# A change to a kernel

A Trainium2 kernel in raw Bass. Each change is traced through the code before it is run; then its result is given, and at the end why.

## The inputs

From the reference program:

~~~python
D_MODEL = 1024
BATCH = 1
SEQ = 256
DEPTH = 2
GRID_W = 64
CTX_LEN = 256
D_FF = 2816
MIX_W = D_MODEL
A_W = MIX_W // 2
B_W = MIX_W - A_W
GMLP_GROUPS = 4
GMLP_CH = A_W // GMLP_GROUPS
GMLP_CHUNK = 128
HGRN_HEADS = 4
HGRN_K = B_W // HGRN_HEADS
HGRN_V = B_W // HGRN_HEADS
HGRN_CHUNK = 64
IN_W = 2 * A_W + 5 * B_W
N_MOD = 9
EPS = 1e-6
POS_THETA = 10000.0
_first_inputs = first_inputs
_narrow_inputs = first_inputs
HEAD_DIM = 128
BLOCK = 128
NEG_INF = -1e30
RET_HEADS = D_MODEL // 256
RET_DK = 128
RET_DV = 256
RET_CHUNK = 128
RET_THETA = 10000.0
SWA_HEADS = D_MODEL // HEAD_DIM
SWA_KV_HEADS = 2
WINDOW = 128
T5_BUCKETS = 32
T5_MAX_DIST = 128
AX_HEADS = D_MODEL // HEAD_DIM
AX_KV_HEADS = 2
AX_THETA = 10000.0
D_FF_2 = 4 * D_MODEL
N_EVEN = (DEPTH + 1) // 2
N_ODD = DEPTH // 2
RET_Q = RET_HEADS * RET_DK
RET_V = RET_HEADS * RET_DV
SWA_Q = SWA_HEADS * HEAD_DIM
SWA_KV = SWA_KV_HEADS * HEAD_DIM
EVEN_IN = 2 * RET_Q + 2 * RET_V + SWA_Q + 2 * SWA_KV
def setup_inputs(seed=0):
    out = dict(first_inputs(seed))
    for name, value in second_inputs(seed + 1).items():
        if name != "x":
            out[name + "_2"] = value
    return out
def setup_inputs(seed=0):
    import zlib
    import numpy as np
    out = dict(_drawn_inputs(seed))
    spreads = {}
    factors = {'norm_mix_2': 3.181,
     'ret_norm_2': 8.0,
     'swa_q_norm_2': 8.0,
     'swa_k_norm_2': 8.0,
     'swa_sink_2': 8.0,
     't5_table_2': 4.087,
     'ax_q_norm_2': 8.0,
     'ax_k_norm_2': 8.0,
     'norm_mlp_2': 3.478}
    for name, (base, spread) in spreads.items():
        noise = np.random.default_rng([zlib.crc32(name.encode()), seed]).standard_normal(out[name].shape)
        drawn = base * np.exp(spread * noise) if base else spread * noise
        out[name] = __import__('jax').numpy.asarray(drawn.astype(out[name].dtype))
    for name, factor in factors.items():
        out[name] = (out[name] * factor).astype(out[name].dtype)
    return out
~~~

## The kernel

This version passes the check below. Parts that the changes do not touch are left out, as marked.

~~~python
from contextlib import ExitStack
import numpy as np
import concourse.bass as bass
from concourse import mybir
from concourse.alu_op_type import AluOpType as ALU
F32 = mybir.dt.float32
F32R = mybir.dt.float32r
U8 = mybir.dt.uint8
ACT = mybir.ActivationFunctionType
AXX = mybir.AxisListType.X
P = 128
D = 1024
KB = D // P
NL = 256
# ... lines 15 to 17 left out
SLOT = KB * 256
EPS = 1e-6
NEG = -1.0e30
TINY = 1.0e-19
LEVELS = 7
# ... lines 23 to 33 stand in the diff
    _at += _n
PRM_N = _at
def plan_slots():
    plan, slot, unit, ada = [], 0, 0, ADA_START
    def phase(kind, slots, units, rate=0, **more):
        nonlocal slot, unit, ada
        plan.append(dict(kind=kind, slot=slot, slots=slots, unit=unit, units=units, ada=ada, rate=rate, **more))
        slot += slots
        unit += units
        ada += min(rate * slots, ADA_UNITS - ada)
    norm = 0
    def do_norm(**more):
        nonlocal norm
        plan.append(dict(kind="norm", index=norm, slot=slot, unit=unit, ada=ada, **more))
        norm += 1
    def ffn(l, which, rate, tokens):
        do_norm(gain=("g_ffn1", "g_ffn2")[which], layer=l, mods=(0 + 6 * which, 1 + 6 * which), tokens=tokens,
                first=(l == 0 and which == 0))
        for t, nb in enumerate(THIRDS):
            if l + which == 0 and t:
                plan.append(dict(kind=("", "setup_loads", "setup")[t]))
            phase("ffn_up", nb, nb, rate, tokens=tokens, blocks=nb, layer=l, third=t)
            if t == 0:
                plan.append(dict(kind="gate", layer=l, mod=2 + 6 * which, half=True, ada=ada))
            phase("down", 4, 4, rate, tokens=tokens, kin=nb, gate=2 + 6 * which, layer=l, per=1, first=(t == 0))
    for l in range(2):
        both, lat = 512, (512 if l == 0 else 256)
# ... lines 61 to 63 left out
        plan.append(dict(kind="mixer", layer=l, unit=unit))
        plan.append(dict(kind="gate", layer=l, mod=5, half=False, ada=ada))
# ... lines 66 to 72 left out
        plan.append(dict(kind="even" if l == 0 else "odd", slot=slot, unit=unit))
# ... lines 74 to 78 left out
    for this, after in zip(plan, plan[1:] + [dict(kind=None)]):
# ... lines 80 to 137 left out
class Tally:
    def __init__(self, eng):
        self.eng, self.n, self.squares = eng, {}, 0
    def at(self, sem):
        return self.n.get(id(sem), 0)
    def skip(self, sem, by=1):
        self.n[id(sem)] = self.at(sem) + by
    def take(self, sem, by=1):
        self.skip(sem, by)
        self.eng.wait_ge(sem, self.at(sem))
def build(nc, T):
    ctx = ExitStack()
    with ctx:
        base = [nc.sbuf_base + (-nc.sbuf_base) % 64]
        def place(name, shape, dt=F32, at=None):
            size = int(np.prod(shape[1:])) * (1 if dt == U8 else 4)
            if at is None:
                at = base[0]
                base[0] += size + (-size) % 32
                assert base[0] <= nc.sbuf_usable_end, (name, base[0])
            return nc.alloc_sbuf_tensor_at(name, shape, dt, offset=at)
        def room(nbytes):
            at = base[0]
            base[0] += nbytes
            assert base[0] <= nc.sbuf_usable_end, base[0]
            return at
        def sem(name):
            return ctx.enter_context(nc.semaphore(name))
        X = place("X", [P, KB, 512])
        aH, aG, aZ, aT = room(32768), room(32768), room(57344), room(8192)
        HH = place("HH", [P, KB, 512], F32R, aH)
        HL = place("HL", [P, KB, 512], F32R, aH + 16384)
        GH = place("GH", [P, KB, 512], F32R, aG)
        GL = place("GL", [P, KB, 512], F32R, aG + 16384)
# ... lines 172 to 191 stand in the diff
        BS = place("BS", [P, 4, P])
# ... lines 193 to 196 left out
        LG = place("LG", [P, 3, 8])
# ... lines 198 to 204 stand in the diff
        BREL = place("BREL", [8, 512], F32, aZ + 15424)
        Ztm = place("Ztm", [P, 4, 4, 512], F32, aZ)
        Zfm = place("Zfm", [P, 3, 4, 512], F32, aZ + 32768)
        assert 32768 + 24576 == 57344
        V, I = Ztm[:, 0], Ztm[:, 3]
        KK = Ztm[:, 1:3]
        U, Q, OG = Zfm[:, 0], Zfm[:, 1], Zfm[:, 2]
        LF = [place("LF0", [P, 4, 512], F32, aZ), place("LF1", [P, 4, 512], F32, aZ + 32768)]
        GHI = place("GHI", [P, 2, 4, 512], F32R, aH)
        GLO = place("GLO", [P, 2, 4, 512], F32R, aH + 16384)
        E = [place("E0", [P, 8, P], F32, aZ), place("E1", [P, 8, P], F32, aZ + 4096)]
        KF = place("KF", [P, 2, 4, P], F32, aZ + 32768)
        KS = place("KS", [P, 4, P], F32, aZ + 32768 + 4096)
        KE = [place("KE0", [P, 4, P], F32, aZ + 32768 + 4096), place("KE1", [P, 4, P], F32, aZ + 32768 + 6144)]
        DIAG = place("DIAG", [P, 4, 512], F32, aZ)
        T8 = place("T8", [P, 4, 512], F32, aT)
# ... lines 221 to 227 stand in the diff
        VA = Z2[:, 8:16, :].rearrange("p (b c) t -> p b (c t)", b=2)
        DK = place("DK", [P, 4, 512], F32, aZ + 36864)
        TB = place("TB", [P, HEADS, 384], F32, aZ + 36864 + 8192)
# ... lines 231 to 237 left out
        TAB = place("TAB", [P, 2048], F32, aM)
# ... lines 239 to 245 stand in the diff
        w_landed = [sem("w_landed0"), sem("w_landed1")]
# ... lines 247 to 254 stand in the diff
        t5_ready, brel_mm, brel_ready = sem("t5_ready"), sem("brel_mm"), sem("brel_ready")
        bias_stored, bias_landed = sem("bias_stored"), sem("bias_landed")
        x_ready = sem("x_ready")
        sq_ready, sq_used = sem("sq_ready"), sem("sq_used")
        var_ready, std_ready = sem("var_ready"), sem("std_ready")
        t_ready, hh_ready, h_ready = sem("t_ready"), sem("hh_ready"), sem("h_ready")
        gh_ready, gl_ready = sem("gh_ready"), sem("gl_ready")
        dve_chain, act_chain = sem("dve_chain"), sem("act_chain")
        dve_to_act, act_to_dve = sem("dve_to_act"), sem("act_to_dve")
        dve_to_pe, act_to_pe = sem("dve_to_pe"), sem("act_to_pe")
        pe_to_dve, pe_to_act = sem("pe_to_dve"), sem("pe_to_act")
        ws_landed, lb_landed, tab_landed = sem("ws_landed"), sem("lb_landed"), sem("tab_landed")
        bc_landed, out_done = sem("bc_landed"), sem("out_done")
        arg_ready, exp_ready = sem("arg_ready"), sem("exp_ready")
        lr_ready, lr_used = sem("lr_ready"), sem("lr_used")
        ps_ready, kt_ready, kf_ready = sem("ps_ready"), sem("kt_ready"), sem("kf_ready")
        o_ready, o_read = sem("o_ready"), sem("o_read")
        ke_ready, u_ready, state_ready = sem("ke_ready"), sem("u_ready"), sem("state_ready")
        mods_read = sem("mods_read")
        gate_made, gate_read = sem("gate_made"), sem("gate_read")
# ... lines 275 to 287 left out
        def cols(ap, m):
# ... lines 289 to 301 stand in the diff
            if ph["kind"] == "in_even":
                return 2 if 4 <= i < 8 or i == 17 else 0
            return 2 if ph["kind"] == "in_odd" and i == 5 else 0
        CHAIN = [(0, 2, 3, False), (1, 3, 2, False), (0, 3, 0, True), (1, 2, 1, True), (0, 0, 1, True), (1, 1, 0, True)]
# ... lines 306 to 318 stand in the diff
            first_ada(1)
            sp.dma_start(X[:, :, NL:2 * NL], T["ctx"].rearrange("(k p) t -> p k t", p=P)).then_inc(x_landed, 16)
            for i in range(2, 7):
# ... lines 322 to 329 stand in the diff
                sp.dma_start(HOT[:], T["c_hot"]).then_inc(hot_landed, 16)
                sp.dma_start(T5[0:32, :], T["t5"]).then_inc(hot_landed, 16)
                stage(0)
            def stage(l):
                sp.dma_start(WS[:], T["ws"][l]).then_inc(ws_landed, 16)
                sp.dma_start(BS[:], T["bs"][l].partition_broadcast(P).rearrange("p (g t) -> p g t", g=4))\
                    .then_inc(ws_landed, 16)
            def tables(ph):
                for p in range(2):
# ... lines 339 to 344 stand in the diff
            def bounds(ph):
                sp.wait_ge(mm_done, ph["slot"])
# ... lines 347 to 356 stand in the diff
                if "slots" in ph:
                    def body(it, ph=ph, first=False):
                        for j in range(2):
                            slot = it * 2 + (ph["slot"] + j)
                            if not first:
                                sp.wait_ge(lo_ready, slot * 2 + 2)
                                weight_load(slot, j)
                            if ph["kind"] == "in_even" and it == 2 and j == 0:
# ... lines 365 to 372 stand in the diff
                if ph["kind"] == "gate" and ph["layer"] == 0 and ph["mod"] == 8:
                    sp.wait_ge(gate_made, 1)
                    stage(1)
            sp.wait_ge(bank_read[0], END_UNIT + BANK_CREDIT)
            sp.wait_ge(bank_read[1], END_UNIT + BANK_CREDIT)
            sp.dma_start(T["out"].rearrange("(k p) t -> p k t", p=P), X[:, :, 0:NL]).then_inc(out_done, 16)
            sp.wait_ge(out_done, 16)
        @block.tensor
        def _(pe):
# ... lines 382 to 385 left out
                return pe.matmul(out, a_lo, b_hi, start=False, stop=stop)
# ... lines 387 to 402 stand in the diff
                    if each is not None:
# ... lines 404 to 423 left out
            def column_sums(out, start=True, stop=True, N=512):
                n.take(sq_ready)
                buf = S2[:, n.squares % 2, 0:N]
                n.squares += 1
                pe.matmul(out, ones, buf, start=start, stop=stop).then_inc(sq_used, 1)
            def norm(ph):
                N = ph["tokens"]
                early = 0 if ph["first"] or ph.get("after_final") else 6
                if ph["first"]:
                    first_rows(0)
                for kb in range(early, KB):
# ... lines 435 to 447 stand in the diff
            def weights_phase(ph, normed, before):
                kind, N = ph["kind"], ph["tokens"]
                hbase = n.at(h_ready)
                loop = kind not in ("w_in", "in_even", "in_odd")
# ... lines 452 to 454 left out
                g_step = 2 if before in ("even", "odd") else 1
                gbase = n.at(gl_ready) - g_blocks // g_step
# ... lines 457 to 459 left out
                def body(it):
                    for j in range(2):
# ... lines 462 to 473 left out
                            mm = fm_slot(slot, j, j, N, lambda kb: HH[:, kb, 0:N], lambda kb: HL[:, kb, 0:N], each=each)
# ... lines 475 to 481 stand in the diff
                    for v in range(2):
# ... lines 483 to 494 left out
                if kind == "ffn_up":
                    n.skip(gl_ready, ph["blocks"])
                if kind == "mlp_up":
                    n.skip(gl_ready, 16)
# ... lines 499 to 501 left out
            def spatial_gate(ph, i):
# ... lines 503 to 507 left out
                for g in ((0, 1, 2) if i == 4 else (3,)):
# ... lines 509 to 513 left out
                    mm.then_inc(pe_to_dve, 1)
            def mixer(ph):
# ... lines 516 to 607 left out
                for h in range(4):
                    n.take(sq_ready)
                    buf = S2[:, n.squares % 2, :]
                    n.squares += 1
                    for tb in range(tbs):
                        at = 2 * (tbs * h + tb)
                        mm = pe.matmul(bank(0)[:, at:at + 2], buf[:, P * tb:P * tb + P], ones[:, 0:2], start=True, stop=True)
                    mm.then_inc(sq_used, 1)
                for h in range(4):
                    n.take(dve_to_pe)
                    pe.matmul(bank(1 + h)[:, 0:N], ones, DIAG[:, h, 0:N], start=True, stop=True).then_inc(pe_to_dve, 1)
                n.skip(gl_ready, 8)
            def rotate(mat, blocks):
                for i in range(blocks // 2):
# ... lines 622 to 627 stand in the diff
                    for s in range(2):
                        mm = pe.matmul(bank(4 + h)[:, NL * s:NL * s + NL], Z2[:, 4 + h, P * s:P * s + P], Z2[:, h, :],
                                       start=True, stop=True)
                    mm.then_inc(pe_to_dve, 1)
                for h in range(4):
                    n.take(dve_to_pe)
# ... lines 634 to 645 left out
                n.skip(gl_ready, 4)
            def attention(ph):
# ... lines 648 to 650 left out
                for i in range(4):
                    n.take(sq_ready)
                    buf = S2[:, n.squares % 2, :]
# ... lines 654 to 662 left out
                for h in range(HEADS):
# ... lines 664 to 666 left out
                    if h % 4 == 3:
                        mm.then_inc(pe_to_dve, 1)
                for h in range(HEADS):
                    if h % 4 == 0:
                        n.take(dve_to_pe)
                    if h >= 4:
                        n.take(kf_ready)
                    for jb in range(2):
                        for b in range(2):
                            mm = pe.transpose(bank(h % 4)[:, NL * jb + P * b:NL * jb + P * b + P],
                                              SB_[:, h, b, P * jb:P * jb + P], ident)
# ... lines 678 to 686 left out
                n.skip(gl_ready, 4)
# ... lines 688 to 715 stand in the diff
                    norm(ph)
# ... lines 717 to 727 left out
                elif kind == "setup":
# ... lines 729 to 735 stand in the diff
                    if normed:
                        n.skip(h_ready, KB)
        @block.scalar
        def _(act):
# ... lines 740 to 754 left out
            def square(dst_n, src):
                if n.squares >= 2:
                    act.wait_ge(sq_used, n.squares - 1)
                act.activation(S2[:, n.squares % 2, 0:dst_n], src, ACT.Square).then_inc(sq_ready, 1)
# ... lines 759 to 762 left out
            def norm(ph):
                N = ph["tokens"]
# ... lines 765 to 787 left out
            def ffn_up(ph):
                N = ph["tokens"]
                u0 = ph["unit"] + BANK_CREDIT
                def body(it):
                    after_slot(ph, it, 0, 2)
                    act.wait_ge(bank_read[1], it * 2 + u0)
                    for m in range(2):
                        act.activation(S2[:, m, 0:N], bank(m)[:, 0:N], ACT.Silu).then_inc(bank_read[0], 1)
# ... lines 796 to 800 left out
            def mlp_up(ph):
                before = n.at(dve_to_act)
                def body(it):
                    for j in range(2):
                        after_slot(ph, it, j, 2)
                        c = slice(256 * j, 256 * j + 256)
                        for m in range(2):
                            act.wait_ge(dve_to_act, it * 4 + (before + 2 * j + m - 3))
                            act.activation(S2[:, m, c], bank(2 * j + m)[:, 0:NL], ACT.Relu).then_inc(bank_read[j], 1)
                        for m in range(2):
                            act.wait_ge(dve_to_act, it * 4 + (before + 1 + 2 * j + m))
# ... lines 812 to 830 left out
            def w_in(ph):
# ... lines 832 to 958 left out
            def attention(ph):
# ... lines 960 to 972 left out
                for half in range(2):
                    n.take(dve_to_act)
                    if even:
                        c = slice(8 * half, 8 * half + 8)
                        act.activation(SM[:, 2, c], SM[:, 2, c], ACT.Exp)
                    for i in range(8 * half, 8 * half + 8):
# ... lines 979 to 994 left out
            def setup(ph):
                act.wait_ge(sums_landed, 16)
                act.activation(MC[:], SUMS[:, 0:2048].rearrange("p (d v t) -> p d v t", d=2, v=8), ACT.Copy)
                act.activation(MEND[:], SUMS[:, 2048:2304].rearrange("p (d t) -> p d t", d=2), ACT.Copy)
# ... lines 999 to 1007 stand in the diff
                if ph["kind"] in handlers:
# ... lines 1009 to 1015 left out
        def _(dve):
# ... lines 1017 to 1020 left out
            def split_lo(slot, j):
                for h in range(2):
                    dve.wait_ge(hi_ready, slot * 2 + (h + 1))
                    dve.tensor_tensor(WL[:, j, 4 * h:4 * h + 4, :], RAW[:, j, 4 * h:4 * h + 4, :],
                                      WH[:, j, 4 * h:4 * h + 4, :].bitcast(F32), ALU.subtract).then_inc(lo_ready, 1)
            def after_slot(ph, it, s, body_slots):
                slot0 = ph["slot"] + s
# ... lines 1028 to 1041 stand in the diff
                    link(dve.tensor_scalar(MODS[:, ph["mod"]], MODS[:, ph["mod"]], 0.5, None, ALU.mult))
                dve.engine_nop().then_inc(mods_read, 1)
                n.skip(mods_read)
            def inverse_rms(src, dst, width, signal, ready):
                dve.tensor_scalar(dst, src, 1.0 / width, EPS, ALU.mult, ALU.add).then_inc(signal, 1)
                n.take(ready)
                link(dve.reciprocal(dst, dst))
            def norm(ph):
# ... lines 1050 to 1056 stand in the diff
                    dve.tensor_tensor(MT[:], v, b, ALU.add).then_inc(mods_read, 1)
                    n.take(mods_read)
                    g = PRM[ph["gain"]] + KB * l
                    link(dve.scalar_tensor_tensor(MODS[:, mods[1]], MT[:], 1.0, cols(PR[:, g:g + KB], 2), ALU.add, ALU.mult))
                if mods and not ph["first"]:
                    modulations()
# ... lines 1063 to 1075 stand in the diff
                    for kb in range(KB):
                        ins = dve.scalar_tensor_tensor(X[:, kb, 0:N], X[:, kb, 0:N], PR[:, g + kb:g + kb + 1],
# ... lines 1078 to 1081 left out
                hbase = n.at(h_ready)
                dve.wait_ge(gl_ready, n.at(gl_ready))
                if hbase:
                    dve.wait_ge(h_ready, hbase)
                def scaled(kb):
                    if kb >= 2:
                        dve.wait_ge(h_ready, hbase + kb - 1)
                    for s, t in streams(N):
                        if mods:
                            a = MODS[:, mods[1], kb, s:s + 1]
                        else:
                            g = PRM[ph["gain"]] + KB * l + kb
                            a = PR[:, g:g + 1]
# ... lines 1095 to 1110 left out
                n.skip(h_ready, KB)
# ... lines 1112 to 1118 left out
            def ffn_up(ph):
                N = ph["tokens"]
# ... lines 1121 to 1126 stand in the diff
                    for m in range(2):
                        dve.wait_ge(bank_read[0], it * 2 + (u0 + m + 1))
# ... lines 1129 to 1135 left out
                n.skip(gh_ready, ph["slots"])
                n.skip(gl_ready, ph["slots"])
            def mlp_up(ph):
                u0, g0, l0 = ph["unit"] + BANK_CREDIT, n.at(gh_ready), n.at(gl_ready)
# ... lines 1140 to 1152 left out
                n.skip(gh_ready, 2 * ph["slots"])
                n.skip(gl_ready, 2 * ph["slots"])
            def down(ph):
                N, per = ph["tokens"], ph["per"]
                def body(it):
# ... lines 1158 to 1163 stand in the diff
                                x = blk(X, it * 4 + (2 * v + m), t)
                                if ph["gate"] is None:
                                    ins = dve.tensor_tensor(x, bank(2 * v + m)[:, t], x, ALU.add)
                                else:
                                    a = MODS[:, ph["gate"], bass.ds(it * 4 + (2 * v + m), 1), s:s + 1]\
# ... lines 1169 to 1171 left out
                repeat(dve, 2, body, ph is not PLAN[-1])
            def splits_only(ph):
# ... lines 1174 to 1179 stand in the diff
                    dve.wait_ge(bank_read[p], ph["unit"] + BANK_CREDIT)
            def prepare(ph, i):
                l, N = ph["layer"], ph["tokens"]
                tbs = N // P
                if i == 2:
# ... lines 1185 to 1191 left out
                    dve.tensor_tensor(v3, v3, cols(vs, P), ALU.mult).then_inc(dve_to_pe, 1)
                if i in (5, 6):
# ... lines 1194 to 1196 left out
                    for g in ((0, 1) if i == 5 else (2, 3)):
                        n.take(pe_to_dve)
                        t = T2[:, g % 2, 0:N]
                        gg = PRM["g_gmlp"] + 4 * l + g
                        link(dve.scalar_tensor_tensor(t.rearrange("p (b t) -> p b t", b=tbs),
                                                      bank(4 + g % 3)[:, 0:N].rearrange("p (b t) -> p b t", b=tbs),
                                                      PR[:, gg:gg + 1], bc(BS[:, g, :], tbs), ALU.mult, ALU.add))
# ... lines 1204 to 1256 left out
            def mixer(ph):
# ... lines 1258 to 1261 left out
                for d in range(2):
                    n.take(act_to_dve)
                    rest(GLO[:, d], LF[d][:], GHI[:, d]).then_inc(dve_to_pe, 1)
# ... lines 1265 to 1325 left out
                def k_copy(used):
# ... lines 1327 to 1329 left out
                    if used:
                        dve.wait_ge(lr_used, n.at(lr_used) + 2)
# ... lines 1332 to 1337 left out
                dve.wait_ge(lr_used, n.at(lr_used) + 2)
# ... lines 1339 to 1346 left out
                for h in range(4):
                    dve.tensor_tensor(DIAG[:, h, 0:N].rearrange("p (b t) -> p b t", b=tbs), bc(ident, tbs),
                                      cols(VS[:, tbs * h:tbs * h + tbs], P), ALU.mult).then_inc(dve_to_pe, 1)
                def head(h):
                    n.take(pe_to_dve)
                    if h >= 2:
                        dve.wait_ge(gl_ready, n.at(gl_ready))
                    t = T2[:, h % 2, 0:N]
                    gg = PRM["g_hgrn"] + 4 * l + h
                    link(dve.scalar_tensor_tensor(t, Q[:, h, 0:N], PR[:, gg:gg + 1], bank(1 + h)[:, 0:N], ALU.mult, ALU.mult))
                    dve.tensor_tensor(t, t, OG[:, h, 0:N], ALU.mult).then_inc(dve_to_act, 1)
                def lower(h):
                    n.take(gh_ready)
                    rest(GL[:, 4 + h, 0:N], T2[:, h % 2, 0:N], GH[:, 4 + h, 0:N]).then_inc(gl_ready, 1)
                    n.skip(gl_ready)
# ... lines 1362 to 1366 left out
                dve.wait_ge(gl_ready, n.at(gl_ready))
            def rope(blocks, rot, c, s):
                n.take(pe_to_dve)
                z = Z2[:, 0:blocks, :]
                dve.tensor_tensor(rot[:], PSA[:, 0:blocks // 2, :].rearrange("p a (b t) -> p (a b) t", b=2),
                                  bc(TAB[:, s:s + NL], blocks), ALU.mult)
# ... lines 1373 to 1379 stand in the diff
                    link(dve.tensor_scalar(DK[:, h, :], TAB[:, 1024:1536], LG[:, 2, h:h + 1], None, ALU.mult))
# ... lines 1381 to 1385 left out
                for h in range(4):
                    n.take(pe_to_dve)
                    dve.scalar_tensor_tensor(RP[:, h, :], bank(4 + h), float(P) ** -0.5, DK[:, h, :], ALU.mult, ALU.mult)\
                        .then_inc(dve_to_pe, 1)
# ... lines 1390 to 1392 left out
                sums = PSA[:, 4:6, :].rearrange("p a t -> p (a t)")
                dve.tensor_scalar(rrs, sums, 1.0 / (2 * P), EPS, ALU.mult, ALU.add).then_inc(dve_to_act, 1)
                n.skip(act_to_dve)
            def finish_retention():
                rrs = RRS[:].rearrange("p h t -> p (h t)")
                link(dve.reciprocal(rrs, rrs))
                for b in range(KB):
                    g = PRM["g_ret"] + b
                    ins = dve.scalar_tensor_tensor(RY[:, b, :], RY[:, b, :], PR[:, g:g + 1], RRS[:, b // 2, :],
# ... lines 1402 to 1411 left out
            def attention(ph):
# ... lines 1413 to 1425 left out
                dve.engine_nop().then_inc(dve_to_pe, 1)
# ... lines 1427 to 1456 left out
                for half in range(2):
# ... lines 1458 to 1462 left out
                    dve.tensor_tensor(s16[:, c, :], s16[:, c, :], cols(SM[:, 4, c], NL), ALU.mult).then_inc(dve_to_pe, 1)
# ... lines 1464 to 1490 left out
def kernel(**inputs):
# ... lines 1492 to 1519 left out
    for l in range(2):
        stream += ffn(a["ffn1_w1"][l], a["ffn1_w3"][l], a["ffn1_w2"][l])
        w = a["w_in"][l]
# ... lines 1523 to 1527 left out
    for l in range(2):
# ... lines 1529 to 1532 left out
        for h in range(2):
            stream += whole(a["w_mlp_up_2"][l][:, 2 * D * h:2 * D * h + 2 * D])
# ... lines 1535 to 1552 stand in the diff
        "decay": a["ret_decay_logit_2"].reshape(8), "sink": a["swa_sink_2"].reshape(8), "t5": a["t5_table_2"],
        **shape_constants(),
    }
    arrays = {f"in_{k}": np.ascontiguousarray(v) for k, v in arrays.items()}
    nc = bacc.Bacc("TRN2", target_bir_lowering=False, num_devices=1, dynamic_dma_scratch_size=1024)
    T = {k[3:]: nc.dram_tensor(k, v.shape, mybir.dt.from_np(v.dtype), kind="ExternalInput").ap() for k, v in arrays.items()}
    T["out"] = nc.dram_tensor("out_0", (D, NL), F32, kind="ExternalOutput").ap()
    build(nc, T)
    r = run_bass_kernel_spmd(nc, [arrays], core_ids=[0])
    return r.results[0]["out_0"].T.reshape(1, NL, D)
~~~

## The check

Each version is built for the chip and then run in the instruction-level simulator with its race detector on. The run must end, and the outputs must be finite and agree with the reference within bounds. A version can fail by a data race, a semaphore race, a deadlock, NaN or inf, wrong values, a read of memory that it has not written, or a refusal by the build. The simulator fills memory that was never written with NaN and refuses most reads of bytes that still belong to an earlier tile.

## Change 1, to the kernel above

~~~diff
--- before.py
+++ after.py
@@ -23,11 +23,12 @@
 ADA_START = 16
 ADA_PER_LAYER = 72
 ADA_UNITS = 2 * ADA_PER_LAYER
+ADA_HELD = 128
 MLPB = 32
 HEADS = 8
 PRM = {}
 _at = 0
-for _name, _n in (("cond", 16), ("b_ada", 144), ("g_ffn1", 16), ("g_mix", 16), ("g_ffn2", 16), ("g_final", 8),
+for _name, _n in (("sel", 2), ("b_ada", 144), ("g_ffn1", 16), ("g_mix", 16), ("g_ffn2", 16), ("g_final", 8),
                   ("g_mix2", 16), ("g_mlp2", 16), ("g_gmlp", 8), ("g_hgrn", 8), ("g_ret", 8),
                   ("g_swa", 2), ("g_ax", 2)):
     PRM[_name] = _at
@@ -172,20 +173,20 @@
         RAW = place("RAW", [P, 2, KB, 256])
         WH = place("WH", [P, 2, KB, 256], F32R)
         WL = place("WL", [P, 2, KB, 256], F32R)
-        ADA = place("ADA", [P, 2, KB, P])
+        ADA = place("ADA", [P, KB, 256])
         RSTD = place("RSTD", [P, 512])
         S2 = place("S2", [P, 2, 512], F32, aT)
         T2 = place("T2", [P, 2, 512], F32, aT + 4096)
-        ROWS = place("ROWS", [2, 2, 512], F32, aT + 4096)
         POS = place("POS", [P, 4 * 68], F32, aT)
         aM = room(9216)
         MC = place("MC", [P, 2, 8, P], F32R, aM)
         MEND = place("MEND", [P, 2, P], F32R, aM + 8192)
         MASK = place("MASK", [P, 8, P], U8)
-        SMALL = place("SMALL", [P, 4, P])
+        aSmall = room(2048)
+        SMALL = place("SMALL", [P, 4, P], F32, aSmall)
         ident, ones, rot_ret, rot_ax = (SMALL[:, i, :] for i in range(4))
         PR = place("PR", [P, PRM_N])
-        SC = place("SC", [P, KB, 2])
+        SC = place("SC", [P, KB, 32], F32, aSmall + 1024)
         MODS = place("MODS", [P, 9, KB, 2])
         MT = place("MT", [P, KB, 2])
         WS = place("WS", [P, 4, P])
@@ -198,7 +199,7 @@
         SM = place("SM", [P, 5, 16])
         QS = place("QS", [P, 16])
         GAIN = place("GAIN", [P, 1])
-        Zada = place("Zada", [P, 14, KB, P], F32, aZ)
+        Zada = place("Zada", [P, 7, KB, 256], F32, aZ)
         SUMS = place("SUMS", [P, 26 * P], F32, aZ)
         HOT = place("HOT", [33, 512], F32, aZ + 13312)
         T5 = place("T5", [33, 8], F32, aZ + 15360)
@@ -221,7 +222,9 @@
         PS = place("PS", [P, 4, P], F32, aZ + 32768 + 6144)
         LK = place("LK", [P, LEVELS, P], F32, aT)
         RQ = place("RQ", [P, LEVELS, P], F32, aT + 3584)
-        QHAT = place("QHAT", [P, 2, 2, P])
+        aQhat = room(2048)
+        QHAT = place("QHAT", [P, 2, 2, P], F32, aQhat)
+        ROWS = place("ROWS", [P, 2, 256], F32, aQhat)
         STATE = [place("ST0", [P, 4, 4, P], F32, aG + 8192), place("ST1", [P, 4, 4, P], F32, aG + 16384 + 8192)]
         LB = [place("LBA", [P, 2, 2, 512], F32, aG + 8192), place("LBB", [P, 2, 2, 512], F32, aG + 16384 + 8192)]
         Z2 = place("Z2", [P, 36, NL], F32, aZ)
@@ -239,7 +242,8 @@
         G2H = GH[:, :, :].rearrange("p a (b t) -> p (a b) t", b=2)
         G2L = GL[:, :, :].rearrange("p a (b t) -> p (a b) t", b=2)
         PSA = ctx.enter_context(nc.psum_tensor("PSA", [P, 8, 512], F32))
-        MODP = PSA[:, 7, 0:2 * ADA_UNITS]
+        MODP = PSA[:, 7, 0:2 * ADA_HELD]
+        ADAR = PSA[:, 7, 256:512]
         def bank(i):
             return PSA[:, i, :]
         scratch = nc.dram_tensor("scratch_bias", (HEADS, P * 513), F32, kind="Internal")
@@ -247,8 +251,8 @@
         hi_ready, lo_ready = sem("hi_ready"), sem("lo_ready")
         mm_done = sem("mm_done")
         bank_read = [sem("bank_read0"), sem("bank_read1")]
-        ada_landed = [sem("ada_landed0"), sem("ada_landed1")]
-        zada_landed, ada_done = [sem(f"zada_landed{i}") for i in range(7)], sem("ada_done")
+        ada_landed, zada_landed = sem("ada_landed"), [sem(f"zada_landed{i}") for i in range(7)]
+        ada_used, rows_copied, ada_done = sem("ada_used"), sem("rows_copied"), sem("ada_done")
         par_landed, sums_landed, x_landed = sem("par_landed"), sem("sums_landed"), sem("x_landed")
         hot_landed = sem("hot_landed")
         cond_ready = sem("cond_ready")
@@ -289,13 +293,10 @@
             return ap.unsqueeze(2).to_broadcast([P, ap.shape[-1], m])
         def blk(ap3, i, sl):
             return ap3[:, bass.ds(i, 1), sl].rearrange("p a f -> p (a f)")
-        def ada_count(ph, it):
-            return 0 if ph["kind"] == "w_in" and ph["ada"] + 2 * it + 1 >= ADA_UNITS else ph["rate"]
-        def ada_at(ph, it, j, k):
-            return it * (2 * ph["rate"]) + (ph["ada"] + j * ph["rate"] + k)
-        def ada_turn(ph, j, k):
-            u = ph["ada"] + j * ph["rate"] + k
-            return u % 2, (u - 14) // 2
+        def has_ada(ph, it):
+            return bool(ph["rate"]) and not (ph["kind"] == "w_in" and ph["ada"] + 2 * it + 1 >= ADA_UNITS)
+        def ada_group(ph, it):
+            return it + ph["ada"] // 2
         def token_major(ph, i):
             if ph["kind"] == "w_in":
                 return {0: 4 if ph["layer"] == 0 else 2, 2: 4, 3: 4, 4: 4}.get(i // 2, 0)
@@ -306,13 +307,13 @@
         @block.sync
         def _(sp):
             sp.dma_start(PR[:], T["params"]).then_inc(par_landed, 16)
-            sp.dma_start(SMALL[:], T["c_small"].rearrange("p (a f) -> p a f", a=4)).then_inc(par_landed, 16)
+            sp.dma_start(SMALL[:, 0:2], T["c_small"][:, 0:2 * P].rearrange("p (a f) -> p a f", a=2)).then_inc(par_landed, 16)
+            sp.dma_start(SC[:], T["cond"].rearrange("p (k s) -> p k s", k=KB)).then_inc(par_landed, 16)
             def weight_load(slot, j):
                 sp.dma_start(RAW[:, j], T["weights"][bass.ds(slot, 1)].rearrange("u p f -> p (u f)")
                              .rearrange("p (k c) -> p k c", k=KB)).then_inc(w_landed[j], 16)
             def first_ada(i):
-                sp.dma_start(Zada[:, 2 * i:2 * i + 2], T["w_ada"][2 * i:2 * i + 2].rearrange("u p f -> p u f")
-                             .rearrange("p u (k c) -> p u k c", k=KB)).then_inc(zada_landed[i], 16)
+                sp.dma_start(Zada[:, i], T["w_ada"][i].rearrange("p (k c) -> p k c", k=KB)).then_inc(zada_landed[i], 16)
             first_ada(0)
             sp.dma_start(POS[:], T["c_pos"]).then_inc(x_landed, 16)
             sp.dma_start(X[:, :, 0:NL], T["x"].rearrange("(k p) t -> p k t", p=P)).then_inc(x_landed, 16)
@@ -322,8 +323,7 @@
                 first_ada(i)
                 if i > 4:
                     weight_load(i - 5, i - 5)
-            for u in (14, 15):
-                sp.dma_start(ADA[:, u % 2], T["w_ada"][u].rearrange("p (k c) -> p k c", k=KB)).then_inc(ada_landed[u % 2], 16)
+            sp.dma_start(ADA[:], T["w_ada"][7].rearrange("p (k c) -> p k c", k=KB)).then_inc(ada_landed, 16)
             def setup_loads():
                 sp.wait_ge(t5_ready, 1)
                 sp.dma_start(SUMS[:], T["c_sums"]).then_inc(sums_landed, 16)
@@ -339,6 +339,7 @@
                     sp.wait_ge(bank_read[p], ph["unit"] + BANK_CREDIT)
                 sp.wait_ge(bias_stored, 16)
                 sp.dma_start(TAB[:], T["c_tables"]).then_inc(tab_landed, 16)
+                sp.dma_start(SMALL[:, 2:4], T["c_small"][:, 2 * P:4 * P].rearrange("p (a f) -> p a f", a=2)).then_inc(tab_landed, 16)
                 sp.dma_start(TB[:], bass.AP(scratch, 127, [[512, P], [513 * P, HEADS], [1, 384]])).then_inc(bias_landed, 16)
                 sp.dma_start(SINK8[:], T["sink"].partition_broadcast(P)).then_inc(bc_landed, 16)
                 sp.dma_start(LG[:, 0, :], T["decay"].partition_broadcast(P)).then_inc(bc_landed, 16)
@@ -347,10 +348,10 @@
                 for d in range(2):
                     for r in range(2):
                         sp.dma_start(LB[0][:, d, r, :], T["lb"][d, r].partition_broadcast(P)).then_inc(lb_landed, 16)
-            def ada_load(u, buf):
-                sp.wait_ge(ada_done, u - 1)
-                sp.dma_start(ADA[:, buf], T["w_ada"][bass.ds(u, 1)].rearrange("u p f -> p (u f)")
-                             .rearrange("p (k c) -> p k c", k=KB)).then_inc(ada_landed[buf], 16)
+            def ada_load(g):
+                sp.wait_ge(ada_used, g)
+                sp.dma_start(ADA[:], T["w_ada"][bass.ds(g, 1)].rearrange("u p f -> p (u f)")
+                             .rearrange("p (k c) -> p k c", k=KB)).then_inc(ada_landed, 16)
             for ph in PLAN:
                 if ph["kind"] == "setup_loads":
                     setup_loads()
@@ -365,8 +366,8 @@
                                 tables(ph)
                             if ph["kind"] == "w_in" and ph["layer"] == 1 and it == 1 and j == 1:
                                 bounds(ph)
-                            for k in range(ada_count(ph, it)):
-                                ada_load(ada_at(ph, it, j, k), ada_turn(ph, j, k)[0])
+                        if has_ada(ph, it):
+                            ada_load(ada_group(ph, it))
                     if ph["slot"] == 0:
                         body(0, first=True)
                     repeat(sp, ph["slots"] // 2, body, loop=ph["kind"] not in ("w_in", "in_even"), first=int(ph["slot"] == 0))
@@ -387,16 +388,23 @@
             def slot_half(slot, kb):
                 if kb % 4 == 0:
                     pe.wait_ge(lo_ready, slot * 2 + (LO_CREDIT + 1 + kb // 4))
-            def ada_unit(u, buf, src):
+            def ada_rows(out, src):
                 for kb in range(KB):
-                    mm = pe.matmul(MODP[:, bass.ds(u * 2, 2)], src[:, buf, kb, :], SC[:, kb, :],
-                                   start=(kb == 0), stop=(kb == KB - 1))
+                    q = kb % 4
+                    mm = pe.matmul(out[32 * q:32 * q + 32, :], SC[:, kb, :], src[:, kb, :], start=(kb < 4), stop=(kb >= 4))
+                mm.then_inc(ada_used, 1)
+            def ada_columns(col, buf):
+                for c in range(2):
+                    mm = pe.matmul(MODP[:, bass.ds(col + 2 * c, 2)], ROWS[:, buf, P * c:P * c + P], sel,
+                                   start=True, stop=True)
                 mm.then_inc(ada_done, 1)
-            def ada_units(ph, it, j):
-                for k in range(ada_count(ph, it)):
-                    buf, before = ada_turn(ph, j, k)
-                    pe.wait_ge(ada_landed[buf], it * (16 * ph["rate"]) + 16 * (before + 1))
-                    ada_unit(ada_at(ph, it, j, k), buf, ADA)
+            def ada_turn(ph, it):
+                pe.wait_ge(mods_read, n.at(mods_read))
+                pe.wait_ge(ada_landed, it * 16 + 16 * (ph["ada"] // 2 - 6))
+                ada_rows(ADAR, ADA)
+            def ada_finish(ph, it):
+                pe.wait_ge(rows_copied, it + (ph["ada"] // 2 + 1))
+                ada_columns(it * 4 + 2 * (ph["ada"] % ADA_HELD), 0)
             def fm_slot(slot, par, j, N, src_hi, src_lo, nk=KB, start=True, stop=True, each=None):
                 for kb in range(nk):
                     slot_half(slot, kb)
@@ -435,13 +443,11 @@
                     column_sums(bank(4)[:, 0:N], kb == 0, kb == KB - 1, N)
                 if ph.get("mods"):
                     if ph["first"]:
-                        first_rows(1)
-                        for g in range(2, 4):
-                            first_columns(g - 2)
+                        for g in range(1, 8):
                             first_rows(g)
-                        first_columns(2)
-                        first_columns(3)
-                    n.take(mods_read)
+                            first_columns(g - 1)
+                        first_columns(7)
+                    n.skip(mods_read)
             def unit_sums(ph, u):
                 for kb in (2 * u, 2 * u + 1):
                     column_sums(bank(4)[:, 0:ph["tokens"]], kb == 0, False, ph["tokens"])
@@ -475,7 +481,8 @@
                         mm.then_inc(mm_done, 1)
                         if ph["squares"] and 2 * it + j:
                             unit_sums(ph, 2 * it + j - 1)
-                        ada_units(ph, it, j)
+                        if has_ada(ph, it):
+                            (ada_finish if j else ada_turn)(ph, it)
                         if kind == "w_in":
                             spatial_gate(ph, jj)
                 def body_of_two_slot_units(it):
@@ -622,6 +629,7 @@
                     mm = pe.matmul(bank(i), mat, Z2[:, 2 * i:2 * i + 2, :], start=True, stop=True)
                 mm.then_inc(pe_to_dve, 1)
             def retention(ph):
+                pe.wait_ge(tab_landed, 32)
                 rotate(rot_ret, 8)
                 n.take(dve_to_pe)
                 for h in range(4):
@@ -688,28 +696,19 @@
             def first_rows(g):
                 if g == 0:
                     pe.wait_ge(cond_ready, 1)
-                out = bank(5 + g % 2)[0:2, :]
-                for half in range(2):
-                    u = 4 * g + 2 * half
-                    if u < 14:
-                        pe.wait_ge(zada_landed[u // 2], 16)
-                        src = Zada[:, u:u + 2]
-                    else:
-                        for b in range(2):
-                            pe.wait_ge(ada_landed[b], 16)
-                        src = ADA[:, 0:2]
-                    for kb in range(KB):
-                        mm = pe.matmul(out[:, 256 * half:256 * half + 256], SC[:, kb, :], src[:, :, kb, :],
-                                       start=(kb == 0), stop=(kb == KB - 1))
-                mm.then_inc(pe_to_dve, 1)
+                if g >= 2:
+                    pe.wait_ge(rows_copied, g - 1)
+                if g < 7:
+                    pe.wait_ge(zada_landed[g], 16)
+                else:
+                    pe.wait_ge(ada_landed, 16)
+                ada_rows(bank(5 + g % 2)[:, 0:256], Zada[:, g] if g < 7 else ADA)
             def first_columns(g):
-                n.take(dve_to_pe)
-                for c in range(4):
-                    u = 4 * g + c
-                    pe.matmul(MODP[:, 2 * u:2 * u + 2], ROWS[:, g % 2, P * c:P * c + P], ident[0:2, 0:2],
-                              start=True, stop=True).then_inc(ada_done, 1)
+                pe.wait_ge(rows_copied, g + 1)
+                ada_columns(4 * g, g % 2)
             n.skip(gl_ready, GL_CREDIT)
-            pe.wait_ge(par_landed, 32)
+            sel = PR[:, PRM["sel"]:PRM["sel"] + 2]
+            pe.wait_ge(par_landed, 48)
             for i, ph in enumerate(PLAN):
                 kind = ph["kind"]
                 if kind == "norm":
@@ -729,7 +728,10 @@
                     pe.wait_ge(hot_landed, 32)
                     pe.matmul(bank(4)[0:8, :], T5[:], HOT[:], start=True, stop=True).then_inc(brel_mm, 1)
                 elif kind == "gate":
-                    n.take(mods_read)
+                    if ph["half"]:
+                        n.skip(mods_read)
+                    else:
+                        n.take(mods_read)
                 else:
                     normed = PLAN[i - 1]["kind"] == "norm"
                     weights_phase(ph, normed, PLAN[i - 2 if PLAN[i - 1]["kind"] == "gate" else i - 1]["kind"])
@@ -999,9 +1001,8 @@
                 act.wait_ge(brel_ready, 1)
                 act.dma_start(scratch.ap().rearrange("h (r x) -> h r x", r=P)[:, :, 0:512],
                               BREL[:].unsqueeze(1).to_broadcast([HEADS, P, 512])).then_inc(bias_stored, 16)
-            act.wait_ge(par_landed, 32)
-            act.activation(SC[:], PR[:, PRM["cond"]:PRM["cond"] + 16].rearrange("p (k s) -> p k s", k=KB), ACT.Silu)\
-                .then_inc(cond_ready, 1)
+            act.wait_ge(par_landed, 48)
+            act.activation(SC[:], SC[:], ACT.Silu).then_inc(cond_ready, 1)
             handlers = {"norm": norm, "ffn_up": ffn_up, "mlp_up": mlp_up, "down": down, "w_in": w_in, "in_even": in_proj,
                         "in_odd": in_proj, "mixer": mixer, "setup": setup}
             for ph in PLAN:
@@ -1028,14 +1029,20 @@
                 if ph is PLAN[-1] and slot0 + body_slots * it + 2 >= SLOTS:
                     return
                 split_lo(it * body_slots + (slot0 + 2), slot0 % 2)
+            def rows_copy(ph, it):
+                if has_ada(ph, it):
+                    g = ada_group(ph, it)
+                    dve.wait_ge(ada_used, g + 1)
+                    dve.tensor_copy(ROWS[:, 0, :], ADAR).then_inc(rows_copied, 1)
             def rest(out, value, hi):
                 return dve.tensor_tensor(out, value, hi.bitcast(F32), ALU.subtract)
             def modulation(l, mod):
                 u = ADA_PER_LAYER * l + KB * mod
-                return (MODP[:, 2 * u:2 * u + 2 * KB].rearrange("p (k s) -> p k s", k=KB),
+                held = u % ADA_HELD
+                return (MODP[:, 2 * held:2 * held + 2 * KB].rearrange("p (k s) -> p k s", k=KB),
                         cols(PR[:, PRM["b_ada"] + u:PRM["b_ada"] + u + KB], 2))
             def gate(ph):
-                dve.wait_ge(ada_done, ph["ada"])
+                dve.wait_ge(ada_done, ph["ada"] // 2)
                 v, b = modulation(ph["layer"], ph["mod"])
                 link(dve.tensor_tensor(MODS[:, ph["mod"]], v, b, ALU.add))
                 if ph["half"]:
@@ -1050,7 +1057,7 @@
                 N, l = ph["tokens"], ph.get("layer", 0)
                 mods = ph.get("mods")
                 def modulations():
-                    dve.wait_ge(ada_done, ph["ada"])
+                    dve.wait_ge(ada_done, ph["ada"] // 2)
                     v, b = modulation(l, mods[0])
                     dve.tensor_tensor(MODS[:, mods[0]], v, b, ALU.add)
                     v, b = modulation(l, mods[1])
@@ -1063,13 +1070,13 @@
                 n.take(sq_used, KB)
                 inverse_rms(bank(4)[:, 0:N], RSTD[:, 0:N], D, var_ready, std_ready)
                 if ph["first"]:
-                    for g in range(4):
-                        n.take(pe_to_dve)
+                    for g in range(8):
+                        dve.wait_ge(ada_used, g + 1)
                         if g >= 2:
-                            dve.wait_ge(ada_done, 4 * (g - 1))
-                        dve.tensor_copy(ROWS[:, g % 2, :], bank(5 + g % 2)[0:2, :]).then_inc(dve_to_pe, 1)
-                        if g < 2:
-                            split_lo(g, g)
+                            dve.wait_ge(ada_done, g - 1)
+                        dve.tensor_copy(ROWS[:, g % 2, :], bank(5 + g % 2)[:, 0:256]).then_inc(rows_copied, 1)
+                        if g in (3, 7):
+                            split_lo(g // 4, g // 4)
                     modulations()
                 if ph.get("final"):
                     g = PRM["g_final"]
@@ -1121,6 +1128,7 @@
                 u0, g0, l0 = ph["unit"] + BANK_CREDIT, n.at(gh_ready), n.at(gl_ready)
                 def body(it):
                     after_slot(ph, it, 0, 2)
+                    rows_copy(ph, it)
                     after_slot(ph, it, 1, 2)
                     dve.wait_ge(gl_ready, it * 2 + l0)
                     dve.wait_ge(mm_done, it * 2 + (ph["slot"] + 2))
@@ -1158,6 +1166,8 @@
                     for v in range(2):
                         for s in range(per):
                             after_slot(ph, it, per * v + s, 2 * per)
+                        if v == 0:
+                            rows_copy(ph, it)
                         dve.wait_ge(mm_done, it * (2 * per) + (ph["slot"] + per * v + per))
                         for m in range(2):
                             for s, t in streams(N):
@@ -1174,6 +1184,8 @@
                 for i in range(ph["slots"]):
                     after_slot(ph, i // 2, i % 2, 2)
                     if ph["kind"] == "w_in":
+                        if i % 2 == 0:
+                            rows_copy(ph, i // 2)
                         prepare(ph, i)
             def read_out(ph):
                 for p in range(2):
@@ -1373,7 +1385,7 @@
                 link(dve.tensor_tensor(z, z, bc(TAB[:, c:c + NL], blocks), ALU.mult))
                 dve.tensor_tensor(z, z, rot[:], ALU.add).then_inc(dve_to_pe, 1)
             def retention(ph):
-                dve.wait_ge(tab_landed, 16)
+                dve.wait_ge(tab_landed, 32)
                 n.take(act_to_dve)
                 link(dve.scalar_tensor_tensor(LG[:, 2, :], LG[:, 0, :], 0.0, LG[:, 1, :], ALU.min, ALU.subtract))
                 for h in range(4):
@@ -1535,18 +1547,20 @@
             stream += deep(a["w_mlp_down_2"][l][2 * D * h:2 * D * h + 2 * D])
     weights = np.concatenate(stream)
     assert weights.shape[0] == SLOTS
-    w_ada = a["w_ada"].reshape(2, KB, P, ADA_PER_LAYER, P).transpose(0, 3, 2, 1, 4).reshape(ADA_UNITS, P, KB * P)
+    w_ada = a["w_ada"].reshape(2, KB, P, ADA_PER_LAYER // 2, 256).transpose(0, 3, 2, 1, 4).reshape(ADA_UNITS // 2, P, SLOT)
     def feat(v):
         return v.reshape(-1, P).T
-    cond = np.stack([a["c"][0], a["c_ctx"]], axis=1).reshape(KB, P, 2).transpose(1, 0, 2).reshape(P, 16)
+    cond = np.zeros((P, KB, 32), np.float32)
+    cond[:, :, 0:2] = np.stack([a["c"][0], a["c_ctx"]], axis=1).reshape(KB, P, 2).transpose(1, 0, 2)
+    sel = (np.arange(P)[:, None] % 32 == np.arange(2)).astype(np.float32)
     params = np.concatenate(
-        [cond, feat(a["b_ada"]), feat(a["norm_ffn1_g"]), feat(a["norm_mix_g"]), feat(a["norm_ffn2_g"]),
+        [sel, feat(a["b_ada"]), feat(a["norm_ffn1_g"]), feat(a["norm_mix_g"]), feat(a["norm_ffn2_g"]),
          feat(a["norm_final_g"]), feat(a["norm_mix_2"]), feat(a["norm_mlp_2"]), feat(a["gmlp_norm_g"]),
          feat(a["hgrn_norm_g"]), feat(a["ret_norm_2"]), feat(a["swa_q_norm_2"]), feat(a["swa_k_norm_2"]),
          feat(a["ax_q_norm_2"]), feat(a["ax_k_norm_2"])], axis=1)
     assert params.shape == (P, PRM_N)
     arrays = {
-        "weights": weights, "w_ada": w_ada, "params": params,
+        "weights": weights, "w_ada": w_ada, "params": params, "cond": cond.reshape(P, KB * 32),
         "x": a["x"][0].T, "ctx": a["ctx"][0].T,
         "ws": a["gmlp_ws"].transpose(0, 3, 1, 2), "bs": a["gmlp_bs"].reshape(2, 512),
         "lb": np.stack([a["hgrn_lb_fwd"], a["hgrn_lb_bwd"]]),
~~~

### Trace

1. The hunks in order.
- Constants: `ADA_HELD = 128`; parameter `cond` (16) becomes `sel` (2).
- Buffers: `ADA` becomes [P, KB, 256]; `ROWS` becomes [P, 2, 256] over `QHAT`; `SC` becomes [P, KB, 32] over `SMALL[:, 2:4]`; `Zada` becomes [P, 7, KB, 256].
- PSUM bank 7: `MODP` in columns 0:256, `ADAR` in 256:512.
- Semaphores: one `ada_landed`, new `ada_used` and `rows_copied`; `ada_done` counts groups.
- Helpers `has_ada`, `ada_group`.
- SP: `cond` load, `par_landed` 48, late load of the rotations, `tab_landed` 32, `ada_load(g)`.
- PE: `ada_rows`, `ada_columns`, `ada_turn`, `ada_finish`, `first_rows`, `first_columns`, and `mods_read` skipped instead of taken.
- ACT: Silu in place. DVE: `rows_copy`, group counts, the first norm's copies.
- Host: `w_ada` by 256 columns, padded `cond`, `sel`.

2. Sizes. `ADA` was 2·8·128·4 = 8192 bytes and is now 8·256·4 = 8192. `Zada` is 7·8·256·4 = 57344, exactly aZ. `SC` is 1024 bytes in the upper half of 2048. `ROWS` is 2048 bytes, as is `QHAT`. `PR` shrinks. No growth. The host array is (72, P, 2048), matching the `(k c)` split.

3. Arithmetic of `ada_rows`. For q = 0, kb 0 starts and kb 4 accumulates into partitions 0:32; q = 3 takes kb 3 and 7 into 96:128. Does one start wipe another's sum? The Trainium skill's PSUM page makes the zero region bank × quadrant, and each group has its own quadrant. Starts in bank 7 also clear the bits of `MODP`, but not its data, and each `MODP` column pair is a single complete matmul. `SC` columns 2..31 are host zeros and Silu(0) = 0, so all 128 rows are written and finite. `sel[p, s]` is one where p % 32 == s, so the second matmul sums the four quadrants. The values come out right.

4. First norm. PE runs rows 0, sums, rows 1, columns 0, rows 2, columns 1, up to columns 7. DVE copy g waits for `ada_used` g+1; copy 2 waits for `ada_done` 1, which columns 0 gives after `rows_copied` 1. PE rows 2 waits for `rows_copied` 1, freeing bank 5. Last trip: rows 7 waits for `rows_copied` 6 and `ada_landed` 16; copy 7 waits for `ada_done` 6; columns 7 waits for `rows_copied` 8. Banks 5 and 6 alternate, so a DVE copy never meets a PE write in its bank. There is no cycle. The removed `pe_to_dve` takes and `dve_to_pe` takes go together with their increments on both sides, so the tallies agree. `split_lo(0,0)` and `(1,1)` remain, at g = 3 and 7.

5. Steady state. Group 8 starts at `ada` = 16: `ada_load(8)` waits for `ada_used` 8, met after rows 7; PE waits for 16·(8−6) = 32; DVE waits for `ada_used` 9; `ada_finish` waits for `rows_copied` 9. Next trip: group 9, landed 48, copied 10. Gate mod 2 waits for `ada_done` = ada//2, the number of groups before it. Is the earlier `ROWS[:, 0]` still being read when copy g+1 writes? `ada_used` for g+1 comes after columns g on PE, and the TensorE page states that matmuls complete in program order. Closed.

6. Is the rate always 1? One group per two slots needs it. The unchanged cut-off `ph["ada"] + 2 * it + 1` already steps two units per trip, which fits rate 1; the calls themselves are left out.

7. Deadlock among SP, PE and DVE? SP loads slots 2it and 2it+1, then blocks in `ada_load` on the previous turn, which needs only earlier slots. DVE reaches `rows_copy` after splitting slot 2it+2; that load comes after `ada_load(it)`, which does not need copy it. PE waits in `ada_finish` only after slot 2it+1, and DVE's copy does not depend on that slot. In w_in, `spatial_gate(5)` follows `ada_finish`, and DVE copies at i = 4 before `prepare(5)`. No cycle appears.

8. Bank 7 collisions. After `ada_turn` PE does not touch bank 7 until `ada_finish`, which waits for the copy. A DVE modulation read is followed by its `mods_read` increment, and `ada_turn` waits for the tally. The skips in norm and half gates only postpone the wait. When no turn follows, as with mod 8 of layer 1, later PE phases wait on `bank_read`, raised by DVE after its gate. Closed.

9. Does the wrap of `MODP` split a phase? The column is `it * 4 + 2 * (ph["ada"] % ADA_HELD)`; a phase starting below 128 and crossing it would ask for columns 256 and up, outside `MODP`. An ffn takes 22 + 12 = 34 units and w_in takes 14. If the mixer's output projection carries the default rate 0, layer 1 begins at 16 + 34 + 14 + 34 = 98. With thirds 8, 8, 6 it goes 106, 110, 118, 122, 128, so a phase ends exactly at 128, the next at 132, and w_in takes the last 12. With rate 1 there, layer 1 would begin at 102 and the third up phase would run 126..132, crossing. Those calls are left out. `phase` defaults rate to 0, and the same call in layer 1 comes after the units end, which favours 0 but does not prove it. Mods 7 and 8 of layer 1 land on held 0..15, whose first contents were read in layer 0.

10. Aliases. `SMALL[:, 2:4]` is loaded in `tables`, after `bank_read` past all ada phases, so `SC` is dead. PE now waits for `tab_landed` 32 before `rot_ret`; DVE also waits for 32, the full count of two DMAs. `QHAT` in a mixer is written after PE work that follows the last `ada_finish` of w_in; the next `ROWS` write waits for an `ada_used` issued by PE after the mixer.

11. `par_landed`: PE and ACT wait for the full 48 before PR, ident, `sel` or `SC` is used. DVE's first reads follow through `cond_ready` and PE.

12. Forecast: no fault is certain on the printed lines. The riskiest new access is the `MODP` write near unit 128; `it * 4 + 2 * (ph["ada"] % ADA_HELD)` holds if a phase boundary falls at 128, as the count with the default rate gives. Otherwise that access would fail first. A pass is expected.

Verdict before the run: it passes the check (chance of passing: 77 in 100).

### Result

The version passed the check. It also gave the right result on a Trainium2 chip.

## Why change 1 passed

A near version failed with a data race:

~~~text
PsumBankConflict: PSUM bank conflict (core 0): DVE READ(PSA) and the earlier PE WRITE(PSA) both use PSUM bank 1, partitions 0-31, and nothing orders them: the earlier instruction is PE instruction #3437 and engine DVE is only synchronized with PE instructions through #3422.
Prior Instruction I-4668 :  PE Matmult out=[dt.float32@PSA_set+512:[[4096, 128], [1, 512]]] in=[dt.float32r@GH_52_set+512:[[4096, 128], [1, 512]], dt.float32r@WL_56_set+384:[[4096, 128], [1, 128]]] start_tensor_calc=False stop_tensor_calc=False tile_size=(128, 128) tile_position=(0, 0) 
[cut]
~~~

From that version to this one:

~~~diff
--- before.py
+++ after.py
@@ -729,5 +729,8 @@
                     pe.matmul(bank(4)[0:8, :], T5[:], HOT[:], start=True, stop=True).then_inc(brel_mm, 1)
                 elif kind == "gate":
-                    n.skip(mods_read)
+                    if ph["half"]:
+                        n.skip(mods_read)
+                    else:
+                        n.take(mods_read)
                 else:
                     normed = PLAN[i - 1]["kind"] == "norm"
~~~

The easiest place to break was the PE side of a gate that follows a mixer. In the mixer, DVE's `head(h)` reads `bank(1 + h)[:, 0:N]`, so `head(0)` reads bank 1. The next weights phase writes the low banks again. The mixer lines printed there show no `bank_read` increment for these reads.

DVE runs the mixer, then the gate, which ends with `dve.engine_nop().then_inc(mods_read, 1)`. For mod 5, `half=False`, so PE runs `n.take(mods_read)` and cannot begin the projection until DVE is past the mixer.

The near version had `n.skip(mods_read)` for every gate. Its message names a PE write at PSA+512, which is bank 1, from GH+512 and WL+384: kb 1, second column block. That kb belongs to the gMLP half of `GH`, so the HGRN heads need not be finished. The DVE read is not named; `head(0)` is the likely one. Half gates follow `ffn_up`, where `bank_read` counts the bank reads. The rule is the PSUM page's: two engines on one bank and quadrant must be ordered. The message shows that here they were not.

The trace in hindsight. The forecast was right, but the deciding line was not examined for its real job. Step 1's "`mods_read` skipped instead of taken" is false for the mod 5 gates, which keep `n.take(mods_read)`. Step 8 tested `mods_read` for bank 7 only, and "Closed" there left bank 1 of the mixer untested; that is the bank the near version lost. The recounted numbers of steps 2, 4 and 5 hold. Step 6 rests on left-out calls; step 9 on the left-out `THIRDS` and the output projection's rate; step 10 partly on unseen mixer lines. The right result settles step 9's doubt about a phase crossing unit 128.

To carry over. When a cross-engine wait is turned into a bare tally skip, list every PSUM bank that the wait kept apart, not only the bank its name refers to. Do this for each phase that can precede it.
